# A change to a kernel

A Trainium2 kernel in raw Bass. Each change is traced through the code before it is run; then its result is given, and at the end why.

## The inputs

From the reference program:

~~~python
D_MODEL = 2048
BATCH = 1
SEQ = 256
DEPTH = 2
CHUNK = 64
N_A = max(1, DEPTH // 2)
N_B = DEPTH - N_A
EPS = 1e-6
PLE_DIM = 256
D_FF = 4 * D_MODEL
SSM_EXPAND = 2
D_INNER = SSM_EXPAND * D_MODEL
SSM_HEADDIM = 64
SSM_HEADS = D_INNER // SSM_HEADDIM
SSM_GROUPS = 8
SSM_STATE = 128
CONV_W = 4
GN = SSM_GROUPS * SSM_STATE
CONV_DIM = D_INNER + 2 * GN
IN_PROJ_DIM = D_INNER + CONV_DIM + SSM_HEADS
MLA_HEADS = 16
QK_NOPE = 128
QK_ROPE = 64
QK_HEAD = QK_NOPE + QK_ROPE
V_HEAD = 128
Q_LORA = 512
KV_LORA = 512
ROPE_THETA = 10000.0
Q_BLOCK = 128
kernel_name = 'yoco_mamba2_mla_hybrid'
~~~

The reference program's inputs, by name, type and shape:

~~~text
x: float32 [1, 256, 2048]
p: float32 [2, 1, 256, 256]
positions: int32 [1, 256]
ln_mix: float32 [2, 2048]
ln_mlp: float32 [2, 2048]
mlp_w1: float32 [2, 2048, 8192]
mlp_w2: float32 [2, 8192, 2048]
ple_norm: float32 [2, 2048]
ple_gate_w: float32 [2, 2048, 2048]
ple_proj_w: float32 [2, 256, 2048]
ssm_in_w: float32 [1, 2048, 10304]
ssm_conv_w: float32 [1, 4, 6144]
ssm_conv_b: float32 [1, 6144]
ssm_dt_bias: float32 [1, 64]
ssm_a_log: float32 [1, 64]
ssm_d: float32 [1, 64]
ssm_norm: float32 [1, 4096]
ssm_out_w: float32 [1, 4096, 2048]
kv_in_norm: float32 [2048]
w_dkv: float32 [2048, 512]
ckv_norm: float32 [512]
w_kr: float32 [2048, 64]
w_uk: float32 [512, 2048]
w_uv: float32 [512, 2048]
k_nope_norm: float32 [128]
k_rope_norm: float32 [64]
w_dq: float32 [1, 2048, 512]
cq_norm: float32 [1, 512]
w_uq: float32 [1, 512, 3072]
q_nope_norm: float32 [1, 128]
q_rope_norm: float32 [1, 64]
mla_out_w: float32 [1, 2048, 2048]
~~~

## The kernel

This version passes the check below. Parts that the changes do not touch are left out, as marked.

~~~python
import math
from contextlib import ExitStack
from itertools import chain
import numpy as np
import concourse.bass as bass
from concourse import mybir
F32, F32R, BF16, I32, U16 = mybir.dt.float32, mybir.dt.float32r, mybir.dt.bfloat16, mybir.dt.int32, mybir.dt.uint16
ALU, ACT, AX = mybir.AluOpType, mybir.ActivationFunctionType, mybir.AxisListType
P = 128
TOK, NT = 256, 2
D = 2048
KT = D // P
# ... lines 13 to 22 left out
MH, NOPE, ROPE, VH, LORA = 16, 128, 64, 128, 512
QH = NOPE + ROPE
HALF = ROPE // 2
QUADS, QUAD = 4, 4
THETA = 10000.0
SCALE = float(QH) ** -0.5
NB = D // 512
# ... lines 30 to 35 left out
SCRATCH = 9216
# ... lines 37 to 40 left out
HADDS = 2 * (4 * NB + NB) + (GROUPS + 3) * NB + 1
# ... lines 42 to 45 left out
SEVENS = 2, 5
SEVEN_TICKS = [sum(4 if m in SEVENS else 2 for m in range(n)) for n in range(KT // 2 + 1)]
BLOCKS = (4, 3, 3, 3, 3, 2)
X_PAIR, Z_PAIR = "BABABB", "ABABAA"
def out_blocks(r):
    first = sum(BLOCKS[:r])
# ... lines 52 to 55 left out
V_MIX, V_MLP, V_PLE, V_KVIN, V_CKV, V_CQ, V_KN, V_QN = 0, 32, 64, 96, 112, 116, 120, 121
# ... lines 57 to 61 left out
class Walk:
# ... lines 63 to 67 left out
    def tick(self, name):
        k = self.k.get(name, 0)
        self.k[name] = k + 1
        return k
    def now(self, name, less=0):
        return self.at(name, self.k.get(name, 0) - less)
# ... lines 74 to 78 left out
    def skip(self, name, n=1):
        self.k[name] = self.k.get(name, 0) + n
def trunk_kernel(nc, x, p, positions, ln_mix, ln_mlp, mlp_w1, mlp_w2, ple_norm, ple_gate_w, ple_proj_w,
# ... lines 82 to 85 left out
    with ctx:
# ... lines 87 to 92 left out
        xa_both = sb("xa", [P, KT, 2, TOK], F32R)
        xa = xa_both[:, :, 0], xa_both[:, :, 1]
        ya = sb("ya_hi", [P, KT, TOK], F32R), sb("ya_lo", [P, KT, TOK], F32R)
        ya_bytes = 4 * KT * TOK
        over_ya = [nc.alloc_sbuf_tensor_at(f"rows{n}", [P, 5 * TOK], F32,
                                           offset=nc.sbuf_base - (2 - n) * ya_bytes + 4 * TOK * 11) for n in range(2)]
# ... lines 99 to 107 left out
        over_pt = nc.alloc_sbuf_tensor_at("rows_pt", [P, NT, 512], F32, offset=nc.sbuf_base - 4 * NT * 512)
# ... lines 109 to 114 left out
        hq = sb("hq", [P, 10, HEADS])
        cos, sin = sb("cos", [P, NT, HALF]), sb("sin", [P, NT, HALF])
        ssq, rstd = sb("ssq", [P, 6, NT, NB]), sb("rstd", [P, 6, NT])
        power, rstd_sq = sb("power", [P, 7, 16]), sb("rstd_sq", [P, 2, NT])
        r_sb, sq_sb, tmp = sb("r_sb", [P, NT, 512]), sb("sq_sb", [P, NT, 512]), sb("tmp", [P, 4, TOK])
        junk = sb("junk", [P, NT, 512], BF16)
# ... lines 121 to 127 stand in the diff
            at[0] += n
            assert at[0] <= SCRATCH, at
            v = scratch[:, a:a + n]
            if len(shape) == 2:
                return v.rearrange("p (a b) -> p a b", a=shape[0])
            if len(shape) == 3:
# ... lines 134 to 161 left out
        words_of_two = [part(NT * 512).bitcast(U16).rearrange("p (t s n) -> p t s n", t=NT, s=2) for _ in range(2)]
# ... lines 163 to 168 left out
        k_t, q_t = (v[:, :, :].rearrange("p t n -> p (t n)").rearrange("p (a b) -> p a b", a=QUAD)
# ... lines 170 to 185 left out
        acc = {"A": bank[0:2], "B": bank[2:4], "M": mid, "T": [tflat[:, 0:512], tflat[:, 512:1024]]}
# ... lines 187 to 203 left out
        S = {n: sem(n) for n in (
# ... lines 205 to 215 left out
            "hadd",
            "sums",
            "rs",
            "tc",
            "p1",
            "ss",
# ... lines 222 to 227 stand in the diff
            "mix",
            "warm",
            "loads",
            "pin",
            "Tv", "vt",
# ... lines 233 to 299 left out
        def c512(start):
            return slice(start, start + 512)
# ... lines 302 to 308 left out
        def _(sp):
            w = Walk(sp)
            def load(view, dst=lambda v: v):
                g = w.tick("G")
                if g >= RAW:
                    sp.wait_ge(S["lo"], w.at("G", g - RAW + 1))
                sp.dma_start(dst(raw[:, g % RAW]), view).then_inc(s_raw[g % RAW], 16)
            def unit(weight, cols, r0=0, jobs=None):
                v = row_tiles(weight)
                for k in range(KT // 2):
                    load(v[:, r0 + 2 * k:r0 + 2 * k + 2, cols])
                    for job in (jobs or {}).get(k, ()):
                        job()
            def rows_of_pair(weight, n, r0=0, jobs=None):
# ... lines 323 to 333 left out
            def lag(n):
                for a, b in ((0, 112), (112, P - n)):
                    sp.dma_start(lagged[n][a + n:b + n], r_sb[a:b, :, :]).then_inc(s_lag[n], 16)
                sp.dma_start(lagged[n][0:n, 1], r_sb[P - n:P, 0]).then_inc(s_lag[n], 16)
# ... lines 338 to 341 left out
            def last_lag():
                if w.tick("turned"):
                    sp.wait_ge(S["Tyt"], w.now("turned") - 1)
# ... lines 345 to 373 left out
            first = row_tiles(in_w)
# ... lines 375 to 378 left out
            for k in range(KT // 2):
                first_chunk(k)
                if k in (2, 4):
                    blk = k // 2 + 1
                    sp.dma_start(h[:, :, c512(512 * blk)], x_in[:, :, c512(512 * blk)]).then_inc(s_x[blk], 16)
# ... lines 384 to 405 left out
            def turn_block():
                n = w.tick("wd")
                words, turned = words_of_two[n % 2], turned_of_two[n % 2]
                sp.wait_ge(S["wd"], n + 1)
                for t in range(NT):
                    sp.dma_start_transpose(turned[:, :, :, t * P:t * P + P].rearrange("p s f n -> p (s f) n"),
                                           words[:, t].rearrange("p s n -> p (s n)")).then_inc(s_turned[n % 2], 16)
            def mlp(layer):
                up, down = mlp_w1[layer], mlp_w2[layer]
                u = row_tiles(up)
                for m, (j, k) in enumerate(UP_FIRST):
                    load(u[:, 2 * k:2 * k + 2, c512(512 * j)])
                    if m in UP_TURNS[layer]:
# ... lines 419 to 434 stand in the diff
            def gates(layer):
                v = row_tiles(ple_proj_w[layer])
                for n in range(NB):
                    load(v[:, :, c512(512 * n)])
                g = row_tiles(ple_gate_w[layer])
                for m, (n, k) in enumerate(DOWN_FIRST):
                    load(g[:, 2 * k:2 * k + 2, c512(512 * n)])
# ... lines 442 to 480 left out
            done = HADDS - NB
            for n in range(NB - 1):
                sp.wait_ge(S["hadd"], done + n)
                sp.dma_start(o[:, :, c512(512 * n)], h[:, :, c512(512 * n)]).then_inc(S["outd"], 16)
            for n, (t, a, b) in enumerate(LAST_PIECES):
                cols = slice(D - 512 + a, D - 512 + b)
                sp.wait_ge(S["hadd"], done + NB - 1 + n)
# ... lines 488 to 490 left out
        def _(pool):
            w = Walk(pool)
            def own(ins):
                ins.then_inc(S["po"], 1)
                w.tick("po")
                pool.wait_ge(S["po"], w.now("po"))
# ... lines 497 to 544 left out
            def stream_root(n):
                pool.wait_ge(S["sums"], (n + 1) * NB)
# ... lines 547 to 600 left out
        def _(act):
# ... lines 602 to 622 left out
            def unit(jobs=None, halves=8, cols=512, gains=None):
                before = w.k.get("G", 0)
                for n in range(halves):
                    if gains is None:
                        split(cols)
                    else:
                        split_gained(gains + 2 * n)
                    for job in (jobs or {}).get(n, ()):
                        job(before)
# ... lines 632 to 637 left out
            def pair_unit(jobs=None):
# ... lines 639 to 659 left out
            def sums_hi(n):
                def job(before=None):
                    act.wait_ge(S["ss"], w.tick("ss") + 1)
                    act.activation(xs_both[:, n, 0], r_sb[:, 1], ACT.Copy).then_inc(S["xh"], 1)
                return job
            def first_shared(bank):
                def job(before):
                    act.wait_ge(S["used"], before + SEVEN_TICKS[SEVENS[-1]] + 3)
                    act.wait_ge(S["sv"], w.tick("p1"))
                    act.activation(tmp[:, 0:2, :].rearrange("p a n -> p (a n)"), acc[bank][0][:, :], ACT.Copy)\
                        .then_inc(S["p1"], 1)
                return job
            def take(dst, pair, signal, func=ACT.Copy, n=None, late=0, root=None):
                def job(before):
                    act.wait_ge(S["used"], w.at("G", before + late))
                    for t in range(NT):
                        scale = 1.0 if n is None else rstd[:, n, t:t + 1]
                        last = act.activation(dst(t), acc[pair][t][:, 0:dst(t).free_size()], func, scale=scale)
                    w.tick(signal)
                    last.then_inc(S[signal], 1)
                return job
            def act_hi(dst, src=None, event=None):
                def job(before=None):
                    name = event or "tm"
                    act.wait_ge(S[name], w.at(name, w.tick(name) + 1))
                    w.tick("ahi")
                    act.activation(dst, tmp[:, :, :] if src is None else src, ACT.Copy)\
                        .then_inc(S["ahi"], 1)
                return job
# ... lines 689 to 696 left out
            def sums(n, blk, event="hadd"):
                def job(before=None):
                    if event == "hadd":
                        act.wait_ge(S["hadd"], w.at("hadd", w.tick("hadd") + 1))
                    squares(lambda t: h[:, t, c512(512 * blk)], lambda t: ssq[:, n, t, blk:blk + 1], "sums")
                return job
            def tiles(dst, blk):
                return dst[0][:, 4 * blk:4 * blk + 4]
            def join_up(before=None):
# ... lines 706 to 711 left out
            def words_of(blk, ahead=1):
                def job(before=None):
                    n = w.tick("wd")
                    words = words_of_two[n % 2]
# ... lines 716 to 718 left out
                    for t in range(NT):
                        src = h[:, t, c512(512 * blk)].bitcast(U16).rearrange("p (n s) -> p s n", s=2)
# ... lines 721 to 729 left out
            def take_narrow(dst, pair, late=1):
                def job(before):
                    act.wait_ge(S["used"], before + late)
                    src = acc[pair][0][:, 0:TOK] if pair else dt_psum
                    act.activation(dst, src, ACT.Copy).then_inc(S["nt"], 1)
# ... lines 735 to 758 left out
                def job(before=None):
                    act.wait_ge(S["rjn"], w.at("rjn", w.tick("rjn") + 1))
                    for j in range(4):
                        last = act.activation(tmp[:, j], row_joined[:, j], ACT.Identity,
                                              scale=taps[:, CONV_W - 1, j:j + 1],
                                              bias=taps[:, CONV_W, j:j + 1])
                    w.tick("c0")
                    last.then_inc(S["c0"], 1)
                return job
            def conv_silu(dst, src=None):
                def job(before=None):
                    act.wait_ge(S["cv"], w.at("cv", w.tick("cv") + 1))
                    w.tick("si")
                    act.activation(dst, tmp[:, :, :] if src is None else src, ACT.Silu).then_inc(S["si"], 1)
# ... lines 773 to 783 left out
                def job(before=None):
                    if b == 0:
                        act.wait_ge(S["csb"], w.at("csb", w.tick("csb")) * (16 * NT) + 16 * NT)
                        act.wait_ge(S["gp"], w.at("gp", w.tick("gp") + 1))
                    for n in range(GH):
                        last = act.activation(dec[b][:, n], dec[b][:, n], ACT.Relu, bias=hqg[:, CS + b, n:n + 1])
                    if b == NT - 1:
                        last.then_inc(S["sg"], 1)
# ... lines 792 to 796 left out
            def cb_between(before=None):
# ... lines 798 to 801 left out
                act.activation(xw_parts[0], xw.rearrange("p h d -> p (h d)"), ACT.Copy).then_inc(S["off"], 1)
# ... lines 803 to 807 left out
            def y_hi(slot):
                def job(before=None):
                    act.wait_ge(S["Tyt"], w.at("Tyt", w.tick("Tyt") + 1))
                    act.wait_ge(S["gg"], w.now("Tyt"))
                    w.tick("ahi")
                    for j in range(4):
                        last = act.activation(ya[0][:, 4 * slot + j], tp[:, j], ACT.Copy, scale=gng[:, j:j + 1])
                    last.then_inc(S["ahi"], 1)
# ... lines 816 to 818 left out
                def job(before=None):
                    for arrived in s_x0 if blk == 0 else (s_x[blk],):
                        act.wait_ge(arrived, 16)
                    sums(0, blk, None)()
# ... lines 823 to 855 left out
            def mlp(layer, pp, first):
                n = 1 + 3 * layer
                w.skip("tr", 2 + layer)
                def unzip(j, up_banks, back=0):
                    def job(before):
                        n = w.tick("wd")
                        words = words_of_two[n % 2]
                        act.wait_ge(S["used"], before - back)
                        act.wait_ge(S["jn"], n - 1)
                        for t in range(NT):
# ... lines 866 to 886 stand in the diff
                w.skip("tr", 2)
                unit({3: [words_of(0), sums(n + 1, 0)], 7: [act_hi(tiles(xa, 0)), words_of(1), sums(n + 1, 1)]})
                unit({1: [act_hi(pt[0][:, :, :], tp[:, 0:2, :], "Tp")],
                      5: [act_hi(tiles(xa, 1)), words_of(2), sums(n + 1, 2)]})
            def gates(layer, pp):
                n = 2 + 3 * layer
                def product(j):
                    return take(lambda t: prj[:, t, c512(512 * j)], (pp[0], "M", pp[1], "M")[j], "pj", late=j + 1)
                def gate(j):
                    take_gate = take(lambda t: r_sb[:, t], pp[j % 2], "gs", ACT.Sigmoid, n)
                    def job(before):
                        if layer and j:
                            act.wait_ge(S["hadd"], w.at("hadd", w.tick("hadd") + 1))
                        take_gate(before)
# ... lines 901 to 908 left out
                if layer == 0:
# ... lines 910 to 914 left out
                    unit({0: [act_hi(tiles(ya, 0), joined, "jn")], 3: [act_hi(tiles(ya, 1), joined, "jn"), gate(2)],
                          5: [words_of(2), sums(n + 1, 2)]})
                    unit({2: [act_hi(tiles(ya, 2), joined, "jn")], 3: [gate(3)],
                          6: [sums(n + 1, 3), act_hi(tiles(ya, 3), tp[:, :, :], "Th")]}, gains=V_MIX + 16)
                else:
                    unit({1: [own_before(gate(0), 2)], 4: [gate(1)]})
                    unit({3: [gate(2)]})
                    act.wait_ge(S["hadd"], w.at("hadd", w.tick("hadd") + 1))
                    for m, (t, a, b) in enumerate(LAST_PIECES):
# ... lines 924 to 931 stand in the diff
                    act.wait_ge(S["rs"], 4)
                    if pair:
                        take(dst, pair, "ev", n=3)(before)
                        act.wait_ge(S["ev"], w.now("ev"))
                    else:
# ... lines 937 to 949 left out
            def kr_copy(before):
                act.wait_ge(S["Tkr"], 1)
                act.activation(kr_t, tbank.rearrange("p (s t) -> p s t", s=2), ACT.Copy).then_inc(S["krt"], 1)
# ... lines 953 to 961 left out
            def squared(dst, src, sums_read, scale=1.0):
                act.wait_ge(S["ev"], w.now("ev"))
# ... lines 964 to 966 left out
                act.activation(dst, src, ACT.Square, scale=scale).then_inc(S["hs"], 1)
# ... lines 968 to 979 left out
            def r_hi():
                act.wait_ge(S["qv"], w.at("qv", w.tick("qv") + 1))
                act.activation(qrp[:, :, ROPE:P].bitcast(F32R), qrp[:, :, 0:ROPE], ACT.Copy).then_inc(S["qh"], 1)
            def copied(dst, gain):
                act.wait_ge(S["Tq"], w.at("Tq", w.tick("Tq") + 1))
                w.tick("qt")
                act.activation(dst, tp[:, :, :], ACT.Copy, scale=gain).then_inc(S["qt"], 1)
# ... lines 987 to 1001 left out
            def prob_copy():
                act.wait_ge(S["Tpt"], w.tick("Tpt") + 1)
                w.tick("ptc")
                act.activation(prob_t, tflat[:, 0:3 * P], ACT.Copy).then_inc(S["ptc"], 1)
# ... lines 1006 to 1061 left out
            for i in (1, 2):
                first = 17 + 12 * (i - 1)
# ... lines 1064 to 1129 left out
            splits(1)
            out_hi(3, 2)
            splits(1)
            prob_copy()
            splits(1)
            out_hi(3, 3)
# ... lines 1136 to 1143 stand in the diff
            w = Walk(dve)
            def own(ins):
                ins.then_inc(S["dv"], 1)
                w.tick("dv")
                dve.wait_ge(S["dv"], w.now("dv"))
            def on(event, n=None):
                dve.wait_ge(S[event], w.at(event, w.tick(event) + 1))
            def signal(ins, event):
                w.tick(event)
                ins.then_inc(S[event], 1)
            def rest(cols=512):
# ... lines 1155 to 1157 left out
                dve.tensor_tensor(w_lo[:, g % SPL, :, 0:cols], raw[:, g % RAW, :, 0:cols],
                                  w_hi[:, g % SPL, :, 0:cols].bitcast(F32), ALU.subtract).then_inc(S["lo"], 1)
            def rest_narrow():
# ... lines 1161 to 1164 left out
                dve.tensor_tensor(v[:, :, 1], narrow(raw[:, g % RAW]), v[:, :, 0].bitcast(F32), ALU.subtract)\
                    .then_inc(S["lo"], 1)
            def rest_gained(col):
# ... lines 1168 to 1173 left out
                last.then_inc(S["lo"], 1)
            def unit(jobs=None, halves=8, cols=512, gains=None):
                before = w.k.get("G", 0)
                for n in range(halves):
                    if gains is None:
                        rest(cols)
                    else:
                        rest_gained(gains + 2 * n)
                    for job in (jobs or {}).get(n, ()):
                        job(before)
            def rest_made(cols=512):
                g = w.tick("G")
                dve.wait_ge(S["hi"], w.at("G", g + 1))
                if cols == 512:
                    dve.tensor_tensor(w_lo[:, g % SPL], raw[:, g % RAW], w_hi[:, g % SPL].bitcast(F32), ALU.subtract)\
                        .then_inc(S["lo"], 1)
                else:
                    dve.tensor_tensor(w_lo[:, g % SPL, 0], raw[:, g % RAW, 0], w_hi[:, g % SPL, 0].bitcast(F32),
                                      ALU.subtract).then_inc(S["lo"], 1)
            def pair_unit(jobs=None):
                before = w.k["G"]
                made = [before + SEVEN_TICKS[m] for m in SEVENS]
# ... lines 1196 to 1229 left out
                        after(tick + 3)
                    else:
                        for k in range(2):
                            rest()
                            after(tick + k)
# ... lines 1235 to 1241 stand in the diff
                    dve.tensor_tensor(s4, a[0][1], s2, ALU.subtract).then_inc(S["ss"], 1)
                return job
            def sums_lo(n):
                def job(before=None):
                    dve.wait_ge(S["xh"], w.tick("xh") + 1)
                    dve.tensor_tensor(xs_both[:, n, 1], r_sb[:, 1], xs_both[:, n, 0].bitcast(F32), ALU.subtract)\
                        .then_inc(S["xs"], 1)
                return job
            def tiles(dst, blk):
                return dst[0][:, 4 * blk:4 * blk + 4], dst[1][:, 4 * blk:4 * blk + 4]
            def lo(dst, src=None):
                def job(before=None):
                    on("ahi")
                    signal(dve.tensor_tensor(dst[1], tmp[:, :, :] if src is None else src,
                                             dst[0].bitcast(F32), ALU.subtract), "act")
                return job
            def join(before=None):
# ... lines 1259 to 1261 left out
                dve.wait_ge(S["act"], w.now("act"))
# ... lines 1263 to 1265 left out
            def gain(col, event="Th", src=None):
                def job(before=None):
                    if event == "jn":
                        dve.wait_ge(S["jn"], w.now("jn"))
                    else:
                        on(event)
                    g = vt[:, col:col + 4]
                    dve.wait_ge(S["act"], w.now("act"))
                    signal(dve.tensor_tensor(tmp[:, :, :], tp[:, :, :] if src is None else src,
                                             g.unsqueeze(2).to_broadcast([P, 4, TOK]), ALU.mult), "tm")
                return job
            def add_scaled(pair, blk, layer):
                def job(before):
                    dve.wait_ge(S["used"], w.at("G", before))
                    for t in range(NT):
                        v = h[:, t, c512(512 * blk)]
                        last = dve.scalar_tensor_tensor(v, acc[pair][t][:, :], rstd_sq[:, layer, t:t + 1], v,
                                                        ALU.mult, ALU.add)
                    signal(last, "hadd")
                return job
            def add(pair, blk, late=0):
                def job(before):
                    dve.wait_ge(S["used"], w.at("G", before + late))
                    for t in range(NT):
                        v = h[:, t, c512(512 * blk)]
                        last = dve.tensor_tensor(v, acc[pair][t][:, :], v, ALU.add)
                    signal(last, "hadd")
                return job
# ... lines 1294 to 1296 left out
            def other_rows(before):
                on("Tv")
                for n, cols in enumerate(V_ROWS):
                    skip = V_MLP if n == 0 else 0
# ... lines 1301 to 1324 left out
            def rope_angles(before):
# ... lines 1326 to 1341 left out
                dve.tensor_scalar(turns, turns, -1.0, math.pi / 2, ALU.mult, ALU.add).then_inc(S["rope_arg"], 1)
# ... lines 1343 to 1459 left out
                def job(before=None):
                    on("ahi")
                    for j in range(4):
                        last = dve.scalar_tensor_tensor(ya[1][:, 4 * slot + j], tp[:, j], gng[:, j:j + 1],
                                                        ya[0][:, 4 * slot + j].bitcast(F32), ALU.mult, ALU.subtract)
                    signal(last, "act")
# ... lines 1466 to 1476 left out
            for n in range(3):
                jobs = {0: [join_rows], 3: [conv_taps(taps_of[n], (1,))], 4: [conv_taps(taps_of[n], (2,))],
# ... lines 1479 to 1513 left out
            def mlp(layer, pp, first):
                def gained(j):
                    return gain(V_PLE + 16 * layer + 4 * j, "jn", joined)
                def square(before):
                    w.tick("tr")
                    on("jn")
                    dve.wait_ge(S["act"], w.now("act"))
                    signal(dve.scalar_tensor_tensor(q_t, joined, 0.0, joined, ALU.max, ALU.mult), "sq")
                def up_lo(j):
                    return lo(tiles(ya, j), q_t)
                def down(n, pair):
                    def job(before):
# ... lines 1526 to 1532 stand in the diff
                    def into(v, src, t):
                        return dve.scalar_tensor_tensor(v, src, rstd_sq[:, layer, t:t + 1], v, ALU.mult, ALU.add)
                    def start(before):
                        on("p1")
                        own(dve.tensor_tensor(one, p6[:, :], one, ALU.add))
                        into(cut[0][0], p1[:, :], 0)
                        own(dve.tensor_tensor(two, p7[:, :], one, ALU.add))
                    def end(before):
                        own(dve.tensor_tensor(one, p5[:, :], one, ALU.add))
                        into(cut[1][0], two, 1)
                        own(into(cut[0][1], one, 0))
# ... lines 1544 to 1571 stand in the diff
                def gated(j):
                    def job(before):
                        on("gs")
                        if j == 0:
                            dve.wait_ge(S["pj"], 4 * layer + 4)
                        own(dve.tensor_tensor(r_sb[:, :, :], r_sb[:, :, :], prj[:, :, c512(512 * j)], ALU.mult))
                        v = h[:, :, c512(512 * j)]
                        signal(dve.tensor_tensor(v, v, r_sb[:, :, :], ALU.add), "hadd")
                    return job
                unit({1: [join, gain(V_PLE + 16 * layer + 8, "jn", joined)], 2: [lo(tiles(xa, 2))],
                      3: [add_scaled(pp[1], 3, layer)]}, halves=4)
                unit({5: [join, gain(V_PLE + 16 * layer + 12, "jn", joined)], 7: [lo(tiles(xa, 3))]}, halves=16)
# ... lines 1584 to 1589 left out
                else:
                    unit({1: [gated(0)], 4: [gated(1)]})
                    unit({3: [gated(2)]})
                    for t, a, b in LAST_PIECES:
                        on("gs")
                        cols = slice(D - 512 + a, D - 512 + b)
                        own(dve.tensor_tensor(r_sb[:, t, a:b], r_sb[:, t, a:b], prj[:, t, cols], ALU.mult))
                        signal(dve.tensor_tensor(h[:, t, cols], h[:, t, cols], r_sb[:, t, a:b], ALU.add), "hadd")
# ... lines 1598 to 1605 stand in the diff
                for t in range(NT):
                    last = dve.tensor_scalar(v[:, t], v[:, t], small[:, col + t:col + t + 1], None, ALU.mult)
                return last
            def normal_cq(before):
                normalised(r_sb, 6, 1).then_inc(S["cn"], 1)
            def gained_kr(before):
# ... lines 1612 to 1685 left out
            def key_rope(before=None):
                own(normalised(kr_tm, 10, 2))
                own(dve.tensor_tensor(kr_tm, kr_tm, bc[:, 4].unsqueeze(1).to_broadcast([P, NT, ROPE]), ALU.mult))
                two = lambda v: (v[:, :, 0:HALF], v[:, :, HALF:ROPE])
                pad_a, pad_b = prob[0][:, 0:NT * HALF], prob[0][:, NT * HALF:2 * NT * HALF]
                pad_a, pad_b = (v.rearrange("p (a b) -> p a b", a=NT) for v in (pad_a, pad_b))
                rotate(two(krp[:, 1]), two(kr_tm), cos[:, :, :], sin[:, :, :], pad_a, pad_b).then_inc(S["kv0"], 1)
# ... lines 1693 to 1804 left out
            rests(2)
            out_lo(3, 2)
            out_add("A", 2, 53)
            rests(2)
            out_lo(3, 3)
# ... lines 1810 to 1817 stand in the diff
            w = Walk(pe)
            def hold(banks, event):
                for b in banks:
                    if b in w.busy:
                        name, k = w.busy[b]
                        pe.wait_ge(S[name], w.at(name, k))
                k = w.tick(event) + 1
                for b in banks:
                    w.busy[b] = event, k
            def on(event):
                pe.wait_ge(S[event], w.at(event + "'", w.tick(event + "'") + 1))
            def half_chunk(x, tile, pair, first, last, cols=512):
                g = w.tick("G")
                pe.wait_ge(S["lo"], w.at("G", g + 1))
                for k in range(2):
# ... lines 1833 to 1840 left out
                    if k == 1:
                        mm.then_inc(S["used"], 1)
                    yield
            def chunk(*args):
                for _ in half_chunk(*args):
                    pass
            def three(dst, x_hi, x_lo, g, c, first, last):
                wh, wl = w_hi[:, g % SPL, c], w_lo[:, g % SPL, c]
# ... lines 1849 to 1855 stand in the diff
                (p1, p6), (p5, p7) = (acc[b] for b in shared)
                def x_part(tile, t):
                    return x[0][:, tile, t * P:t * P + P], x[1][:, tile, t * P:t * P + P]
                for m in range(KT // 2):
                    if need and m % 2 == 0:
                        pe.wait_ge(S["act"], need[m // 2])
# ... lines 1862 to 1868 stand in the diff
                        g = w.tick("G")
                        pe.wait_ge(S["lo"], g + 1)
                        three(p1[:, :], *x_part(2 * m, 0), g, 0, first, last)
                        three(p6[:, :], *s2, g, 1, first, last).then_inc(S["used"], 1)
                        g = w.tick("G")
                        pe.wait_ge(S["lo"], g + 1)
                        three(acc[banks[0]][0][:, :], *x_part(2 * m + 1, 0), g, 0, False, False)
                        three(acc[banks[1]][0][:, :], *s4, g, 1, False, False).then_inc(S["used"], 1)
                        g = w.tick("G")
                        pe.wait_ge(S["lo"], g + 1)
                        three(p5[:, :], *s1, g, 0, first, last)
                        three(p7[:, :], *s3, g, 1, first, last).then_inc(S["used"], 1)
                        g = w.tick("G")
                        pe.wait_ge(S["lo"], g + 1)
                        three(acc[banks[0]][1][:, :], *x_part(2 * m + 1, 1), g, 0, False, False).then_inc(S["used"], 1)
                    else:
                        for k in range(2):
                            g = w.tick("G")
                            pe.wait_ge(S["lo"], g + 1)
# ... lines 1888 to 1891 left out
                            mm.then_inc(S["used"], 1)
            def narrow_chunk(x, dst):
                g = w.tick("G")
                pe.wait_ge(S["lo"], g + 1)
# ... lines 1896 to 1900 left out
                mm.then_inc(S["used"], 1)
# ... lines 1902 to 1908 left out
            def unit(x, pair, event, jobs=None, need=None):
                hold(pair, event)
                for n in range(8):
                    if need and n % 2 == 0:
                        pe.wait_ge(S["act"], w.at("act", need[n // 2]))
                    chunk(x, 2 * n, pair, n == 0, n == 7)
                    for job in (jobs or {}).get(n, ()):
                        job()
# ... lines 1917 to 1926 left out
            def turn_h(blk, updates, scaled=True):
                def job():
                    if updates:
                        pe.wait_ge(S["hadd"], updates)
# ... lines 1931 to 1949 left out
            def turn_x(blk):
                pe.wait_ge(s_x[blk], 16)
                w.skip("act")
                src = lambda j, t: h[:, t, 512 * blk + P * j:512 * blk + P * j + P]
                dst = lambda j, t: first_psum[blk][j // 2][:, j % 2, t * P:t * P + P]
                flip(src, dst, 4, NT).then_inc(S["Th"], 1)
# ... lines 1956 to 1976 left out
            for n in range(8):
# ... lines 1978 to 1982 left out
                pe.wait_ge(S["lo"], g + 1)
# ... lines 1984 to 1986 left out
                first_products(n, xa[1], w_hi, False, n == 7).then_inc(S["used"], 1)
# ... lines 1988 to 2056 left out
            def mlp(layer, pp):
                def up(j, banks):
                    unit(xa, banks[j % 2], "wd")
                def turn_p():
                    pe.wait_ge(S["pin"], 16 * (layer + 1))
# ... lines 2062 to 2065 left out
                w.skip("tm", 2 + layer)
                w.skip("wd", 2 + layer)
                need = needs(4)
                pairs = pp[0], "M"
                for pair in pairs:
                    hold(pair, "wd")
                for j, k in UP_FIRST:
# ... lines 2073 to 2089 stand in the diff
                unit(ya, pp[0], "hadd", {5: [turn_p]})
                unit(ya, pp[1], "hadd")
                w.skip("act", 2)
                w.skip("tm", 4)
                w.skip("wd", 4)
                pe.wait_ge(S["act"], c + 2)
                for n, pair in enumerate((pp[0], "M", pp[1], "M")):
# ... lines 2097 to 2099 left out
                need = c + 1, c + 3, c + 4, c + 5
                for pair in pp:
                    hold(pair, "gs")
                for n, k in DOWN_FIRST:
                    if n == 0 and k % 2 == 0:
                        pe.wait_ge(S["act"], need[k // 2])
# ... lines 2106 to 2111 left out
                if layer:
# ... lines 2113 to 2116 left out
                    pe.wait_ge(S["lo"], g + 2)
# ... lines 2118 to 2138 left out
            def turn_c(n):
                def job():
                    src = (r_sb, sq_sb)[n]
# ... lines 2142 to 2147 left out
                    flip(lambda j, t: src[:, t, P * j:P * j + P], feature, 4, NT).then_inc(S["Th"], 1)
# ... lines 2149 to 2157 left out
            def kv_heads(ready=None):
                for pair in "AB":
                    hold(pair, "ev")
                    for k in (0, 2):
                        if ready and pair == "A":
                            pe.wait_ge(S["act"], ready + k // 2)
                        yield from half_chunk(xa, 4 + k, pair, k == 0, k == 2)
            def ready(acts):
# ... lines 2166 to 2171 left out
                        yield from half_chunk(ya, k, "AB"[n % 2], k == tiles[0], k == tiles[-1])
# ... lines 2173 to 2181 left out
            def turn_heads(src, event):
                on(event)
                hold("TU", "qt")
                flip(lambda j, t: src[:, t, j], feature, QUAD, NT).then_inc(S["Tq"], 1)
# ... lines 2186 to 2289 left out
~~~

## The check

Each version is built for the chip and then run in the instruction-level simulator with its race detector on. The run must end, and the outputs must be finite and agree with the reference within bounds. A version can fail by a data race, a semaphore race, a deadlock, NaN or inf, wrong values, a read of memory that it has not written, or a refusal by the build. The simulator fills memory that was never written with NaN and refuses most reads of bytes that still belong to an earlier tile.

## Change 1, to the kernel above

~~~diff
--- before.py
+++ after.py
@@ -121,7 +121,9 @@
         small = sb("small", [P, 96])
         pos_i = sb("pos_i", [P, NT], I32)
         scratch = sb("scratch", [P, SCRATCH])
-        xs_both = nc.alloc_sbuf_tensor_at("xs", [P, len(SEVENS), 2, 4 * P], F32R, offset=nc.sbuf_base - 4 * SCRATCH)
+        shared_rows = tmp[:, 0:2, :].rearrange("p a n -> p (a n)"), tmp[:, 2:4, :].rearrange("p a n -> p (a n)")
+        shared_sums = (shared_rows, (over_pt[:, 0], over_pt[:, 1]))
+        xs_both = nc.alloc_sbuf_tensor_at("xs", [P, 2 * len(SEVENS), 2, 4 * P], F32R, offset=nc.sbuf_base - 4 * SCRATCH)
         at = [0]
         def part(*shape):
             n, a = math.prod(shape), at[0]
@@ -222,6 +224,7 @@
             "xh",
             "xs",
             "sv",
+            "cf",
             "dv", "po",
             "setup",
             "vec",
@@ -419,16 +422,15 @@
                         turn_block()
                 for q in range(4):
                     if q:
-                        unit(up, c512(q * D + 512))
-                        unit(up, c512(q * D + 2 * 512), jobs={3: [turn_block]})
-                        unit(up, c512(q * D + 3 * 512), jobs={3: [turn_block]})
+                        unit(up, c512(q * D + 2 * 512), jobs={6: [turn_block], 7: [turn_block]})
+                        unit(up, c512(q * D + 3 * 512), jobs={6: [turn_block]})
                     else:
                         unit(up, c512(2 * 512))
                         unit(up, c512(3 * 512), jobs={1: [turn_block], 3: [turn_block]})
                     rows_of_pair(down, 0, q * KT, {3: [turn_block], 11: [turn_block]})
                     if q < 3:
                         rows_of_pair(down, 2, q * KT)
-                        unit(up, c512(q * D + D))
+                        rows_of_pair(up, 4 * q + 4)
                     else:
                         unit(down, c512(2 * 512), q * KT)
                         unit(down, c512(3 * 512), q * KT, {2: [turn_block], 7: [turn_block]})
@@ -866,21 +868,32 @@
                             last = act.activation(words[:, t], halfwords(up_banks[j % 2], t), ACT.Copy)
                         last.then_inc(S["wd"], 1)
                     return job
+                def unzip_sums(c):
+                    def job(before):
+                        n = w.tick("wd")
+                        words = words_of_two[n % 2]
+                        act.wait_ge(S["cf"], w.tick("cf") + 1)
+                        act.wait_ge(S["jn"], n - 1)
+                        for t in range(NT):
+                            src = shared_sums[t][c].bitcast(U16).rearrange("p (n s) -> p s n", s=2)
+                            last = act.activation(words[:, t], src, ACT.Copy)
+                        last.then_inc(S["wd"], 1)
+                    return job
                 def up_hi(j):
                     return act_hi(tiles(ya, j), q_t, "sq")
+                one, two = (pp[0], "M"), (pp[1], "T")
                 unit(first, halves=16)
                 for q in range(4):
-                    ub = (pp[q % 2], "MT"[q % 2])
                     if q:
-                        unit({3: [unzip(0, ub)], 7: [join_up]})
-                        unit({1: [up_hi(0)], 3: [unzip(1, ub)], 7: [join_up]})
+                        pair_unit({18: [first_shared(two[0])]})
+                        unit({3: [unzip_sums(0)], 4: [unzip_sums(1)], 6: [join_up], 7: [up_hi(0)]})
                     else:
-                        unit({1: [unzip(0, ub, 2)], 3: [unzip(1, ub)], 5: [join_up], 6: [up_hi(0)]})
-                    unit({0: [] if q else [join_up], 1: [up_hi(1)], 3: [unzip(2, ub)], 4: [sums_hi(0)], 7: [join_up]})
-                    pair_unit({1: [up_hi(2)], 3: [unzip(3, ub)], 4: [sums_hi(1)], 8: [join_up], 9: [up_hi(3)], 18: [first_shared(ub[0])]})
+                        unit({1: [unzip(0, one, 2)], 3: [unzip(1, one)], 5: [join_up], 6: [up_hi(0)]})
+                    unit({1 if q else 0: [join_up], 2: [up_hi(1)], 3: [unzip(2, two)], 5: [sums_hi(0)], 7: [join_up]})
+                    pair_unit({1: [up_hi(2)], 3: [unzip(3, two)], 4: [sums_hi(1)], 8: [join_up], 9: [up_hi(3)],
+                               18: [first_shared(two[0])]})
                     if q < 3:
-                        pair_unit({18: [first_shared(pp[1 - q % 2])]})
-                        unit()
+                        pair_unit({18: [first_shared(one[0])]})
                 w.skip("hadd", 3 * NB)
                 act.dma_start(p_sb, p[layer, 0].rearrange("(t p) n -> p t n", p=P)).then_inc(S["pin"], 16)
                 w.skip("jn", 4 * 4 + 2 + layer)
@@ -924,8 +937,9 @@
                         act.wait_ge(S["fin"], m + 1)
                         act.activation(r_sb[:, t, a:b], acc[pp[1]][t][:, a:b], ACT.Sigmoid, scale=rstd[:, n, t:t + 1])\
                             .then_inc(S["gs"], 1)
-            mlp(0, "BA", {1: [act_hi(tiles(xa, 1))], 2: [words_of(2, 2)], 4: [words_of(3, 3)], 6: [sums(1, 1)],
-                          7: [act_hi(tiles(xa, 2))], 9: [sums(1, 2)], 10: [act_hi(tiles(xa, 3))], 12: [sums(1, 3)]})
+            mlp(0, "BA", {1: [act_hi(tiles(xa, 1))], 2: [words_of(2, 2)], 4: [words_of(3, 3), sums_hi(2)], 6: [sums(1, 1)],
+                          7: [act_hi(tiles(xa, 2))], 8: [sums_hi(3)], 9: [sums(1, 2)], 10: [act_hi(tiles(xa, 3))],
+                          12: [sums(1, 3)]})
             gates(0, "AB")
             def take_c(dst, pair, col):
                 def job(before):
@@ -1136,8 +1150,8 @@
             w.skip("hadd", 2 * NB)
             unit({4: [act_hi(tiles(xa, 0)), sums(4, 0)], 5: [words_of(1, 1)]}, halves=7)
             mlp(1, "AB", {0: [words_of(2, 2)], 3: [act_hi(tiles(xa, 1))], 4: [words_of(3, 3)],
-                          6: [act_hi(tiles(xa, 2))], 8: [sums(4, 1)], 9: [act_hi(tiles(xa, 3))], 10: [sums(4, 2)],
-                          12: [sums(4, 3)]})
+                          5: [sums_hi(2)], 6: [act_hi(tiles(xa, 2))], 7: [sums_hi(3)], 8: [sums(4, 1)],
+                          9: [act_hi(tiles(xa, 3))], 10: [sums(4, 2)], 12: [sums(4, 3)]})
             gates(1, "BA")
         @block.vector
         def _(dve):
@@ -1235,7 +1249,7 @@
             def x_sums_of_seven(n, first):
                 def job(before=None):
                     a = [[first[:, k, t * P:t * P + P] for k in range(2)] for t in range(NT)]
-                    s1, s2, s3, s4 = (r_sb[:, 1, n * P:n * P + P] for n in range(4))
+                    s1, s2, s3, s4 = (r_sb[:, 1, k * P:k * P + P] for k in range(4))
                     dve.tensor_tensor(s3, a[0][0], a[1][0], ALU.subtract)
                     own(dve.tensor_tensor(s1, a[1][0], a[1][1], ALU.add))
                     own(dve.tensor_tensor(s2, s1, a[0][0], ALU.subtract))
@@ -1526,7 +1540,27 @@
                         dve.wait_ge(S["sv"], w.now("sv"))
                         add_scaled(pair, n, layer)(before)
                     return job
-                one, two = tmp[:, 0:2, :].rearrange("p a n -> p (a n)"), tmp[:, 2:4, :].rearrange("p a n -> p (a n)")
+                one, two = shared_rows
+                def up_shared(banks):
+                    (_, p6), (p5, p7) = (acc[b] for b in banks)
+                    (first, right), (below, last) = shared_sums
+                    def start(before):
+                        on("p1")
+                        own(dve.tensor_tensor(right, p6[:, :], first, ALU.add))
+                        own(dve.tensor_tensor(below, p7[:, :], right, ALU.add))
+                    def end(before):
+                        dve.tensor_tensor(right, p5[:, :], right, ALU.add)
+                        signal(dve.tensor_tensor(last, p5[:, :], below, ALU.add), "sv")
+                    return start, end
+                def up_all(c, pair):
+                    def job(before):
+                        dve.wait_ge(S["used"], before)
+                        dve.wait_ge(S["sv"], w.now("sv"))
+                        for t in range(NT):
+                            v = shared_sums[t][c]
+                            done = dve.tensor_tensor(v, acc[pair][t][:, :], v, ALU.add)
+                        done.then_inc(S["cf"], 1)
+                    return job
                 def add_shared(n, banks):
                     (p1, p6), (p5, p7) = (acc[b] for b in banks)
                     cut = [[h[:, t, c512(512 * (n + c))] for c in range(2)] for t in range(NT)]
@@ -1544,28 +1578,27 @@
                         own(dve.tensor_tensor(two, p5[:, :], two, ALU.add))
                         signal(into(cut[1][1], two, 1), "sv")
                     return start, end
+                a, b = (pp[0], "M"), (pp[1], "T")
                 unit(first, halves=16)
                 for q in range(4):
-                    mine, other = ((pp[m], "MT"[m]) for m in (q % 2, 1 - q % 2))
                     if q:
-                        unit({7: [square]})
-                        unit({1: [up_lo(0)], 7: [square]})
-                        unit({1: [up_lo(1)], 2: [x_sums_of_seven(0, q_t[:, 0:2])], 5: [sums_lo(0)], 7: [square]})
+                        shared = up_shared(b)
+                        pair_unit({3: [down(2, b[0]), down(3, b[1])], 18: [shared[0]], 19: [shared[1]]})
+                        unit({3: [up_all(0, a[0]), up_all(1, a[1])], 6: [square], 7: [up_lo(0)]})
+                        unit({1: [square], 3: [up_lo(1)], 4: [x_sums_of_seven(0, q_t[:, 0:2])], 6: [sums_lo(0)],
+                              7: [square]})
                     else:
                         unit({5: [square], 7: [up_lo(0)]})
-                        unit({0: [square], 2: [up_lo(1)], 3: [x_sums_of_seven(0, q_t[:, 0:2])], 5: [sums_lo(0)],
-                              7: [square]})
-                    if q == 0:
+                        unit({0: [square], 3: [up_lo(1), x_sums_of_seven(0, q_t[:, 0:2])], 5: [sums_lo(0)], 7: [square]})
                         dve.wait_ge(S["rs"], 3 * layer + 2)
-                    shared = add_shared(0, mine)
+                    shared = add_shared(0, b)
                     pair_unit({1: [up_lo(2), x_sums_of_seven(1, q_t[:, 2:4])], 5: [sums_lo(1)], 8: [square],
                                10: [up_lo(3)], 18: [shared[0]], 19: [shared[1]]})
                     if q < 3:
-                        shared = add_shared(2, other)
-                        pair_unit({3: [down(0, other[0]), down(1, other[1])], 18: [shared[0]], 19: [shared[1]]})
-                        unit({3: [down(2, mine[0]), down(3, mine[1])]})
+                        shared = add_shared(2, a)
+                        pair_unit({3: [down(0, a[0]), down(1, a[1])], 18: [shared[0]], 19: [shared[1]]})
                 qq = pp[1], pp[0]
-                unit({2: [down(0, other[0])], 3: [down(1, other[1])], 6: [join, gained(0)]})
+                unit({2: [down(0, a[0])], 3: [down(1, a[1])], 6: [join, gained(0)]})
                 unit({0: [lo(tiles(xa, 0))], 1: [lo((pt[0][:, :, :], pt[1][:, :, :]), tp[:, 0:2, :])],
                       3: [down(2, qq[0])], 4: [join, gained(1)], 6: [lo(tiles(xa, 1))]})
             def gates(layer, pp):
@@ -1598,8 +1631,9 @@
             add_out = lambda n: before_out(add("BA"[n % 2], n, 2 * n + 2))
             in_gain = lambda col: gain(V_MLP + col, "jn", joined)
             mlp(0, "BA", {0: [lo(tiles(xa, 0))], 1: [gain(V_MLP + 4), add_out(2)], 2: [lo(tiles(xa, 1))],
-                          3: [add_out(3)], 6: [join, in_gain(8)], 8: [lo(tiles(xa, 2))],
-                          9: [join, in_gain(12)], 11: [lo(tiles(xa, 3))]})
+                          3: [add_out(3), x_sums_of_seven(2, tmp[:, 0:2])], 5: [sums_lo(2)], 6: [join, in_gain(8)],
+                          8: [lo(tiles(xa, 2)), x_sums_of_seven(3, tmp[:, 2:4])], 9: [sums_lo(3), join, in_gain(12)],
+                          11: [lo(tiles(xa, 3))]})
             gates(0, "AB")
             def normalised(v, col, n):
                 dve.wait_ge(S["crs"], n)
@@ -1810,8 +1844,9 @@
             unit({0: [lambda before: out_add("B", 3, 57)], 2: [lambda before: out_add("A", 0, 59)],
                   3: [gain(V_MLP + 16)], 4: [lo(tiles(xa, 0)), lambda before: out_add("B", 1, 61)],
                   6: [lambda before: out_add("A", 2, 63)]}, halves=7)
-            mlp(1, "AB", {2: [lambda before: add("B", 3, 0)(before), join, in_gain(20)], 4: [lo(tiles(xa, 1))],
-                          5: [join, in_gain(24)], 7: [lo(tiles(xa, 2))], 8: [join, in_gain(28)], 10: [lo(tiles(xa, 3))]})
+            mlp(1, "AB", {2: [lambda before: add("B", 3, 0)(before), join, in_gain(20)], 4: [lo(tiles(xa, 1)), x_sums_of_seven(2, tmp[:, 0:2])],
+                          5: [sums_lo(2), join, in_gain(24)], 7: [lo(tiles(xa, 2)), x_sums_of_seven(3, tmp[:, 2:4])],
+                          8: [sums_lo(3), join, in_gain(28)], 10: [lo(tiles(xa, 3))]})
             gates(1, "BA")
         @block.tensor
         def _(pe):
@@ -1849,7 +1884,7 @@
                 pe.matmul(dst, x_hi, wh, start=first, stop=False)
                 pe.matmul(dst, x_hi, wl, start=False, stop=False)
                 return pe.matmul(dst, x_lo, wh, start=False, stop=last)
-            def pair_unit(x, banks, shared, event, ready, need=None):
+            def pair_unit(x, sums, banks, shared, event, ready, need=None):
                 hold(banks, event)
                 w.tick(event)
                 w.busy[banks[1]] = event, w.k[event]
@@ -1862,7 +1897,7 @@
                     if m in SEVENS:
                         n = SEVENS.index(m)
                         first, last = n == 0, n == len(SEVENS) - 1
-                        s1, s2, s3, s4 = ([xs_both[:, n, part, k * P:k * P + P] for part in range(2)] for k in range(4))
+                        s1, s2, s3, s4 = ([xs_both[:, sums + n, part, k * P:k * P + P] for part in range(2)] for k in range(4))
                         pe.wait_ge(S["xs"], ready + n)
                         if first:
                             hold(shared, "sv")
@@ -2073,17 +2108,20 @@
                     if j == 0 and k % 2 == 0:
                         pe.wait_ge(S["act"], need[k // 2])
                     chunk(xa, 2 * k, pairs[j], k == 0, k == 7)
+                one, two = (pp[0], "M"), (pp[1], "T")
+                made = 10 * layer + 1
                 for q in range(4):
-                    mine, other = ((pp[m], "MT"[m]) for m in (q % 2, 1 - q % 2))
-                    for j in range(1 if q else 2, 4):
-                        up(j, mine)
+                    if q:
+                        pair_unit(xa, 2, one, two, "cf", made)
+                        w.skip("wd", 2)
+                    for j in range(2, 4):
+                        up(j, two)
                     done = w.k["act"]
                     w.skip("act", 4)
-                    ready = len(SEVENS) * (4 * layer + q) + 1
-                    pair_unit(ya, other, mine, "hadd", ready, [done + 1 + n for n in range(4)])
+                    ready = made + 2 + 2 * q
+                    pair_unit(ya, 0, one, two, "hadd", ready, [done + 1 + n for n in range(4)])
                     if q < 3:
-                        pair_unit(ya, mine, other, "hadd", ready)
-                        up(0, other)
+                        pair_unit(ya, 0, two, one, "hadd", ready)
                 pp = pp[1] + pp[0]
                 c = w.k["act"]
                 w.skip("act")
~~~

### Trace

1. The diff, hunk by hunk.
- Allocation: `shared_rows` names the two halves of `tmp`. `shared_sums` adds `over_pt[:, 0]` and `over_pt[:, 1]`. `xs_both` grows from 2 to 4 slots, 8 KiB to 16 KiB, over `scratch`.
- Semaphore `cf` is added.
- SP `mlp`: for q > 0 the unit for column block 1 goes, and the turns sit at {6, 7} and {6}. The last `unit(up, ...)` of q < 3 becomes `rows_of_pair(up, 4 * q + 4)`.
- ACT `mlp`: `unzip_sums` is new, and the bank roles are fixed as `one`, `two`.
- ACT calls of `mlp`: `sums_hi(2)` and `sums_hi(3)` are added.
- DVE `x_sums_of_seven`: the loop variable is renamed to `k`.
- DVE `mlp`: `up_shared` and `up_all` are new, and the units are rearranged.
- DVE calls of `mlp`: `x_sums_of_seven(2 and 3)` and `sums_lo(2 and 3)` are added.
- PE `pair_unit` takes a slot base `sums`. PE `mlp` runs the pair unit over `xa` with event `cf`, and `ready` is recomputed.

2. `xs` counts. Each layer makes 2 sums from `tmp`, then 2 in each of 4 q trips, so 10. `made = 10 * layer + 1` gives waits of 1 and 2 in layer 0 for the up pairs, through `ready + n`. The down pairs use `made + 2 + 2 * q`: 3, 5, 7, 9, each plus n. Layer 1 starts at 11. The counts agree.

3. Do the new sums read the right tiles? `SEVENS = 2, 5` means tiles 4, 5 and 10, 11. In layer 0, `gain(V_MLP + 4)` fills `tmp` with tiles 4 to 7, and job 3 reads `tmp[:, 0:2]`, tiles 4 and 5. `in_gain(8)` fills tiles 8 to 11, and job 8 reads `tmp[:, 2:4]`, tiles 10 and 11. In both layers the next gain follows on the same queue, after `sums_lo`, whose `xh` wait passes only once ACT has taken the finished sums. This closes.

4. Can these sums block? Layer 0: DVE raises `ss` at job 3, ACT takes it at job 4, DVE waits for `xh` at 5. Then DVE 8, ACT 8, DVE 9. Layer 1: DVE 4, ACT 5, DVE 5, then DVE 7, ACT 7, DVE 8. ACT has issued the splits up to each index before its job, so no cycle forms.

5. Algebra of `up_shared`. `first_shared` leaves p1 in `first`. `start` gives right = p1 + p6 and below = p1 + p6 + p7. `end` gives right = p1 + p6 + p5 and last = p1 + p6 + p7 + p5. `add_shared` builds the same four values. The reads of `right` and `below` follow `own`. Then `up_all` waits for `sv` before it adds the private banks. The values agree.

6. Reuse of `tmp` and `over_pt`. After `up_all` raises `cf`, ACT runs `unzip_sums(0)` and `unzip_sums(1)`, and later `first_shared` on the same engine, whose `p1` gates the next DVE writes. The `pt` tiles are written only after q = 3. What hidden users of `over_pt` or of `scratch` behind slots 2 and 3 do is left out, so nothing rests on that.

7. Words made per q trip on ACT. q = 0: `unzip(0, one, 2)`, `unzip(1, one)`, `unzip(2, two)`, `unzip(3, two)`, four increments of `wd`. q = 1, 2, 3: `unzip_sums(0)`, `unzip_sums(1)`, `unzip(2, two)`, `unzip(3, two)`, again four. `join_up` also runs four times per trip: indices 6, then 1, 7, and 8 of the down pair unit.

8. Turns made per q trip on SP. `turn_block` takes `n = w.tick("wd")` and runs `sp.wait_ge(S["wd"], n + 1)`, one word each.
- q = 0: `jobs={1: [turn_block], 3: [turn_block]}` and `{3: [turn_block], 11: [turn_block]}` in the pair of `down`: four.
- Old q > 0: 1 + 1 + 2 = four.
- New q > 0: `{6: [turn_block], 7: [turn_block]}` is two, `{6: [turn_block]}` one, and the untouched `rows_of_pair(down, 0, q * KT, {3: ..., 11: ...})` two: five.
Does every one of these run? `unit` iterates `for k in range(KT // 2)`, so 0 to 7, and keys 6 and 7 are reached. The body of `rows_of_pair` is left out, but four words at q = 0, and four at each old q > 0, balance only if both keys 3 and 11 fire.

9. Follow q = 1 with B the number of `wd` words before it. SP turn 1 waits for B + 1, made at ACT unit A, index 3. Turn 2 waits for B + 2, ACT index 4. Turn 3, in unit B at load 6, waits for B + 3, made by `unzip(2, two)` at index 3. Turn 4, down pair at 3, waits for B + 4, made by `unzip(3, two)` at ACT tick 3. None of these blocks. Turn 5, down pair at 11, waits for B + 5.

10. Who makes B + 5? After `unzip(3, two)` in q = 1, ACT finishes this down pair unit, runs the second down pair unit with `first_shared(one[0])`, and enters q = 2. There it does `pair_unit({18: [first_shared(two[0])]})`, then four splits of the next unit, and only then `unzip_sums(0)`. Those splits need loads that SP issues after turn 5 on its own queue.

11. Could SP's lead through the ring `raw[:, g % RAW]` save it? Turn 5 is placed in SP's program ahead of the remaining loads of this pair, two further whole pairs, and unit A. A wait at that place stops every later load, whatever the size of `RAW`. ACT's splits and PE's `lo` waits run dry, so `wd` never reaches B + 5.

12. Does an earlier signal supply an extra word? `words_of` runs again only at the end of `mlp`, after q = 3, and the first part (`UP_FIRST`, `UP_TURNS`) is unchanged. The first trip q = 0 is balanced, so B is equal on both sides on entry to q = 1. No spare increment exists there.

13. The remaining places. `cf` rises twice per q > 0 trip, and `pair_unit` ticks it twice through `hold` and `w.tick(event)`. `w.skip("wd", 2)` stands for the two words no longer taken from banks. `unzip_sums` asks for `jn` of n - 1, which earlier joins meet. These close.

14. Weighing. The new sums, the `xs` counts and the `cf` handshake hold on the printed lines. The certain fault is the count of `turn_block`: five waits against four words in q = 1 of layer 0. SP stops at key 11 of the first down pair for a word that depends on its own later loads. A race in hidden scratch users is possible only. The forecast is a deadlock.

Verdict before the run: it deadlocks (chance of passing: 6 in 100).

### Result

The version deadlocked.

~~~text
DeadlockException: Deadlock detected!
simulate(): machine quiescent with 34 timeline(s) still parked — deadlock:
  core 0 I-15711: parked on SemWait { wait: SyncWait { sync_type: semaphore, id: 114, ant_name: Some("lo"), wait_mode: sem_ge_imm, wait_value: Some(345), wait_reg: None }, receive_overhead_ns: 29 }
  core 0 I-2389: parked on SemWait { wait: SyncWait { sync_type: semaphore, id: 125, ant_name: Some("sums"), wait_mode: sem_ge_imm, wait_value: Some(12), wait_reg: None }, receive_overhead_ns: 35 }
~~~

## Trying a fix

Steps 8 to 12 found it: SP calls `turn_block` five times against four `wd` words per later trip. The parked `lo` wait for 345 fits loads stopped behind the fifth; `sums` at 12 matches `stream_root(2)`, likely waiting downstream. One turn must go.

~~~diff
--- before.py
+++ after.py
@@ -424,5 +424,5 @@
                     if q:
                         unit(up, c512(q * D + 2 * 512), jobs={6: [turn_block], 7: [turn_block]})
-                        unit(up, c512(q * D + 3 * 512), jobs={6: [turn_block]})
+                        unit(up, c512(q * D + 3 * 512))
                     else:
                         unit(up, c512(2 * 512))
~~~

Each trip now has four words and four turns. For q > 0 the first two turns stay at loads 6 and 7, and the third and fourth fall at 3 and 11 of the down pair, exactly as in q = 0, with the same ACT joins at 7 and 8. The third join needs SP a few loads ahead, which q = 0 already needs. The remaining risk is a race over `scratch` or `over_pt`, or a later count that the stall hid. Chance of passing: 82 in 100.

The patched version passed the check.

The run confirms the surplus turn: with one removed from the second `up` unit the check passes, though the patched version was not run on a chip. The patch cures the fault and keeps the rest of the change. It gives up the third turn at load 6, which now comes at key 3 of the `down` pair. Dropping key 3 there for q > 0 would also balance the count. The sentence above the result that gives each trip four turns leaves out the two more of q = 3, in the last `unit(down, ...)`, which take words made after ACT's loop. That `lo` and `sums` wait downstream of SP rests partly on left-out lines.

## Why change 1 failed

Each `turn_block` ticks `wd` and runs `sp.wait_ge(S["wd"], n + 1)`, so turns issued must match words made, in order. Before the change each later trip had one turn in each of two `up` units and two in the `down` pair, which balanced the four words. The change put three turns in the `up` units and left the pair's list alone. A chip would hang too: the wait depends on its own later loads.

The trace in hindsight. The forecast was right, and by the real cause. Steps 8 to 11 decided it.
Step 7 is false where it says of every trip "indices 6, then 1, 7, and 8": that holds for q > 0, while q = 0 has 5, then 0, 7 and 8. The total of four stands.
Step 12 is false in "runs again only at the end of `mlp`": `gates` for layer 0 also runs `words_of(2)`. It comes later still, so no spare word exists.
Step 8 gives one count for every q > 0 and leaves out the two turns `{2: [turn_block], 7: [turn_block]}` of q = 3; they are matched by `words_of(0)` and `words_of(1)` after the ACT loop and do not touch q = 1.
Step 8 inferred from balance that keys 3 and 11 fire in the left-out `rows_of_pair`. The doubt in step 6 about hidden users of `scratch` and `over_pt` is settled for the simulator by the patched version, which keeps those buffers.

To carry over. When a change moves jobs between units on several queues, recount per loop trip the increments of each event against the waits that tick it, including job lists in unchanged lines. Then check that no surplus wait stands ahead of the loads its own signal needs.
